# A change to a kernel

A Trainium2 kernel in raw Bass. Each change is traced through the code before it is run; then its result is given, and at the end why.

## The inputs

From the reference program:

~~~python
D_MODEL = 1024
BATCH = 1
SEQ = 128
DEPTH = 2
DEC_BATCH = 1
DEC_SEQ = 256
PAST_LEN = 128
GRID_W = 64
HEAD_DIM = 64
DIFF_HEADS = 4
GQA_HEADS = 8
GQA_KV_HEADS = 2
GQA_GROUP = GQA_HEADS // GQA_KV_HEADS
DIFF_WIDTH = DIFF_HEADS * 2 * HEAD_DIM
GQA_WIDTH = GQA_HEADS * HEAD_DIM
KV_WIDTH = GQA_KV_HEADS * HEAD_DIM
MIX_WIDTH = DIFF_WIDTH + GQA_WIDTH
IN_COLS = 3 * DIFF_WIDTH + GQA_WIDTH + 2 * KV_WIDTH
IN_SPLITS = (DIFF_WIDTH, 2 * DIFF_WIDTH, 3 * DIFF_WIDTH,
             3 * DIFF_WIDTH + GQA_WIDTH, 3 * DIFF_WIDTH + GQA_WIDTH + KV_WIDTH)
D_FF = 2816
N_EXPERTS = 8
TOP_K = 2
N_DENSE = (DEPTH + 1) // 2
N_MOE = DEPTH // 2
Q_BLOCK = 128
ROPE_THETA = 10000.0
EPS = 1e-6
DEEPNORM_ALPHA = (2 * DEPTH) ** 0.25
DEEPNORM_BETA = (8 * DEPTH) ** -0.25
kernel_name = "hybrid_diffusion_diffattn_gqa_moe_step"
~~~

The reference program's inputs, by name, type and shape:

~~~text
x_prompt: float32 [1, 128, 1024]
x_sample: float32 [1, 256, 1024]
cache_a_k: float32 [1, 2, 128, 4, 2, 64]
cache_a_v: float32 [1, 2, 128, 4, 128]
cache_b_k: float32 [1, 2, 128, 2, 64]
cache_b_v: float32 [1, 2, 128, 2, 64]
c: float32 [1, 1024]
c_ctx: float32 [1024]
w_ada: float32 [2, 1024, 6144]
b_ada: float32 [2, 6144]
w_in: float32 [2, 1024, 2304]
w_out: float32 [2, 1024, 1024]
diff_lambda: float32 [2, 4, 64]
diff_subln: float32 [2, 128]
qk_norm_gain: float32 [2, 2, 64]
ln_gain: float32 [2, 2, 1024]
ln_bias: float32 [2, 2, 1024]
w_ffn_gate: float32 [1, 1024, 2816]
w_ffn_up: float32 [1, 1024, 2816]
w_ffn_down: float32 [1, 2816, 1024]
w_router: float32 [1, 1024, 8]
w_moe_gate: float32 [1, 8, 1024, 2816]
w_moe_up: float32 [1, 8, 1024, 2816]
w_moe_down: float32 [1, 8, 2816, 1024]
~~~

## The kernel

This version passes the check below. Parts that the changes do not touch are left out, as marked.

~~~python
import math
from contextlib import ExitStack
import numpy as np
import concourse.bass as bass
from concourse import mybir
F32 = mybir.dt.float32
F32R = mybir.dt.float32r
I32 = mybir.dt.int32
ALU = mybir.AluOpType
ACT = mybir.ActivationFunctionType
AX = mybir.AxisListType.X
P = 128
# ... lines 13 to 15 left out
NT = 3
# ... lines 17 to 26 left out
NE = 8
# ... lines 28 to 67 left out
TABLE = 10
T_KIND, T_BASE, T_NEXT, T_ROW, T_EVEN, T_ODD = [TABLE * k for k in range(6)]
ROWS_MAX = 1248
STORES = 96
# ... lines 72 to 76 left out
def blocks_of(groups, tail, partner):
# ... lines 78 to 80 left out
    if partner:
        out.append((partner, P * groups + tail_tokens(tail), 2 * groups + (tail > 0), 1))
# ... lines 83 to 116 left out
SINGLES = [(0, 1, 0), (0, 2, 0), (1, 0, 0), (1, 1, 0), (1, 2, 0), (2, 0, 0), (2, 1, 0), (2, 2, 0), (3, 0, 0)]
VARIANTS = SINGLES + [(groups, tail, partner) for groups in (1, 2) for tail in range(3) for partner in (1, 2)]
# ... lines 119 to 156 left out
def build(nc, x_prompt, x_sample, cache_a_k, cache_a_v, cache_b_k, cache_b_v, c, c_ctx, w_ada,
# ... lines 158 to 161 left out
    with ctx:
# ... lines 163 to 226 left out
        ranks = sb("ranks", [P, 2, NE])
# ... lines 228 to 234 left out
        ahead_of = sb("ahead_of", [P, 2, NE])
        counted = sb("counted", [P, 4])
        alone = sb("alone", [P, 2, NE])
        table_f = sb("table_f", [P, 6, TABLE])
        sched = sb("sched", [P, 6 * TABLE], I32)
# ... lines 240 to 267 left out
        compared = small[:, 5 * NE * NE:7 * NE * NE].rearrange("p (n a e) -> p n a e", n=2, a=NE)
        in_turn = small[:, 7 * NE * NE:8 * NE * NE].rearrange("p (a e) -> p a e", a=NE)
        before = small[:, 8 * NE * NE:9 * NE * NE].rearrange("p (a e) -> p a e", a=NE)
# ... lines 271 to 362 left out
        rows_out = sem("rows_out")
# ... lines 364 to 430 left out
        def expert_loop(eng, at_top, run):
# ... lines 432 to 437 left out
            last = len(VARIANTS) - 1
            with nc.body(f"{name}_top", valid_engines=on):
                t = nc.snap(count, min_val=0, max_val=NE - 1)
                variant = eng.value_load(sched[0:1, bass.ds(t + T_KIND, 1)], min_val=0, max_val=last)
                def hint(lo, hi):
# ... lines 443 to 446 left out
                    with eng.If(variant < mid + 1):
                        hint(lo, mid)
                    with eng.If(variant > mid):
# ... lines 450 to 456 left out
            for k, (ng, tail, partner) in enumerate(VARIANTS):
                with nc.body(f"{name}_size{k}", valid_engines=on):
                    back = eng.mark_branch_hint_location()
                    top = NE - 2 if partner else NE - 1
                    run(nc.snap(count, min_val=0, max_val=top), ng, tail, partner)
                    nc.regs_alu(count, count, 2 if partner else 1, op=ALU.add)
# ... lines 463 to 468 left out
        def _(sp):
# ... lines 470 to 513 left out
            def experts_of(t):
                return [sp.value_load(sched[0:1, bass.ds(t + at, 1)], min_val=0, max_val=NE - 1)
# ... lines 516 to 527 left out
                then = experts_of(t + 1)
                for pos in range(RING):
                    freed(t, pos + GRANULES - RING)
                    load_granule(then, pos)
            now = experts_of(NE - 1)
            for pos in range(RING, GRANULES):
                freed(NE - 1, pos - RING)
                load_granule(now, pos)
            for i in range(NT):
                sp.wait_ge(out_ready[i], 1)
                dst = y_prompt[0] if i == 0 else y_sample[0][P * (i - 1):P * i, :]
                sp.dma_start(dst, x[:, i, :]).then_inc(y_stored, 16)
            sp.wait_ge(y_stored, 16 * NT)
        @block.gpsimd
        def _(pool):
            n_rstd = [0]
            def rstds(n, width):
                for _ in range(n):
                    n_rstd[0] += 1
                    pool.wait_ge(var_ready, n_rstd[0])
                    pool.tensor_tensor(rstd[:, 0:width], var_in[:, 0:width], neg_half[:, 0:width],
                                       ALU.pow).then_inc(rstd_ready, 1)
            def load_params(l):
                src = [(lam_in[:, :, :], diff_lambda[l].rearrange("a d -> (a d)").partition_broadcast(P)
                        .rearrange("p (a d) -> p a d", a=4)),
                       (subln[:, :], diff_subln[l].partition_broadcast(P)),
                       (qk_gain[:, :, :], qk_norm_gain[l].rearrange("a d -> (a d)").partition_broadcast(P)
                        .rearrange("p (a d) -> p a d", a=2)),
                       (cache_a[:, 0, :], cache_a_k[0, l].rearrange("t h c d -> t (h c d)")),
                       (cache_a[:, 1, :], cache_a_v[0, l].rearrange("t h d -> t (h d)")),
                       (cache_b[:, 0, :], cache_b_k[0, l].rearrange("t h d -> t (h d)")),
                       (cache_b[:, 1, :], cache_b_v[0, l].rearrange("t h d -> t (h d)"))]
                for dst, s in src:
                    pool.dma_start(dst, s).then_inc(params_loaded, 16)
            def load_ln(l, which):
                dst = ln_rows(2 * l + which)
                pool.dma_start(dst[0], ln_gain[l, which].partition_broadcast(P)).then_inc(ln_loaded, 16)
                pool.dma_start(dst[1], ln_bias[l, which].partition_broadcast(P)).then_inc(ln_loaded, 16)
            pool.memset(cond[:, :, :], 0.0).then_inc(pads_cleared, 1)
            pool.memset(bada[:, :], 0.0).then_inc(pads_cleared, 1)
            pool.dma_start(cond_raw[:, 0, :], c_ctx.rearrange("(p k) -> p k", k=KD)).then_inc(cond_loaded, 16)
            pool.dma_start(cond_raw[:, 1, :], c[0].rearrange("(p k) -> p k", k=KD)).then_inc(cond_loaded, 16)
            pool.wait_ge(pads_cleared, 2)
            pool.dma_start(bada[0:12, :], b_ada[0].rearrange("(j n) -> j n", n=512)).then_inc(bada_loaded, 16)
            pool.dma_start(cst[:, :], consts).then_inc(first_loaded, 16)
            pool.dma_start(x[:, 0, :], x_prompt[0]).then_inc(first_loaded, 16)
            pool.dma_start(x[:, 1:3, :], x_sample[0].rearrange("(i p) d -> p i d", p=P)).then_inc(first_loaded, 16)
            pool.dma_start(w_rt[:, :, :], w_router[0].rearrange("(k p) e -> p k e", p=P)).then_inc(router_loaded, 16)
            for l in range(DEPTH):
                if l == 0:
                    load_params(0)
                rstds(3, 8)
                rstds(3, 2)
                pool.wait_ge(post_done, 10 * l + 10)
                pool.wait_ge(qkv_copied, 15 * l + 15)
                pool.dma_start(new_a_k[0, l].rearrange("t h c d -> t (h c d)"), qkv[:, 0, AK:AV]).then_inc(stored, 16)
                pool.dma_start(new_a_v[0, l].rearrange("t h d -> t (h d)"), qkv[:, 0, AV:BQ]).then_inc(stored, 16)
                pool.dma_start(new_b_k[0, l].rearrange("t h d -> t (h d)"), qkv[:, 0, BK:BV]).then_inc(stored, 16)
                pool.dma_start(new_b_v[0, l].rearrange("t h d -> t (h d)"), qkv[:, 0, BV:COLS]).then_inc(stored, 16)
                rstds(3, 4)
                if l == 1:
                    for r0 in range(0, ROWS_MAX, P):
                        tall = min(P, ROWS_MAX - r0)
                        pool.dma_start(y_rows[r0:r0 + tall, :].rearrange("r (c f) -> r c f", f=P),
                                       cst[0:tall, C_ONES:C_ONES + P].unsqueeze(1).broadcast_to([tall, KD, P])
                                       ).then_inc(rows_cleared, 16)
                pool.wait_ge(oT_mm, 6 * l + 6)
                load_ln(l, 0)
                rstds(3, 1)
                pool.wait_ge(x_ready, 6 * l + 3)
                if l == 0:
                    pool.wait_ge(ada_mm, 12)
                    pool.dma_start(bada[0:12, :], b_ada[1].rearrange("(j n) -> j n", n=512)).then_inc(bada_loaded, 16)
                    pool.wait_ge(ada_expanded, 16)
                    load_ln(0, 1)
                    load_params(1)
                else:
                    pool.wait_ge(gather_mm, 16)
                if l == 0:
                    rstds(3, 1)
# ... lines 608 to 613 stand in the diff
                    pool.indirect_dma_start(dst[:, i, :], None, y_rows[0:ROWS_MAX, :],
                                            bass.IndirectOffsetOnAxis(ap=row_at[:, when, i:i + 1], axis=0)
                                            ).then_inc(landed[i], 16)
            for i in range(NT):
                n_rstd[0] += 1
                pool.wait_ge(var_ready, n_rstd[0])
                pool.tensor_tensor(rstd[:, i:i + 1], var_in[:, i:i + 1], neg_half[:, i:i + 1],
                                   ALU.pow).then_inc(rstd_ready, 1)
                if i == 0:
                    pool.wait_ge(ln_loaded, 128)
                    pool.wait_ge(normed, 1)
                    pool.tensor_tensor(x[:, 0, :], x[:, 0, :], ln_par_end[0], ALU.mult).then_inc(gained_0, 1)
            pool.wait_ge(gained_0, 1)
            pool.tensor_tensor(x[:, 0, :], x[:, 0, :], ln_par_end[1], ALU.add).then_inc(out_ready[0], 1)
            pool.wait_ge(stored, 16 * 4 * DEPTH)
        @block.scalar
        def _(act):
            def copy_ada_row(l, j):
                a = 12 * l + j
                act.wait_ge(ada_mm, a + 1)
                if j >= 10:
                    dst = gate2_rows[:, j - 10, :]
                    if l:
                        act.wait_ge(ada_expanded, 16)
                else:
                    dst = ada_row[:, :]
                    if a:
                        act.wait_ge(ada_expanded, 16 * l + ada_expands_before(j))
                act.activation(dst, ps[:, piece_bank(l, j), :], ACT.Copy).then_inc(ada_row_copied, 1)
            def split_proj_weight(l, h):
                k, value, _, hi = proj_half(l, h)
                act.wait_ge(gu_landed[gu_slot[k]], gu_value[k])
                if h == PROJ_HALVES - 1:
                    act.wait_ge(s_mm, UNITS * (l + 1))
                elif h >= 3:
                    if (h - 3) % 2 == 0:
                        act.wait_ge(proj_half_used, 5 * l + (h - 3) // 2 + 1)
                    else:
                        act.wait_ge(qkv_mm, 15 * l + 3 * ((h - 3) // 2) + 3)
                elif l:
                    act.wait_ge(out_mm, 6 * l)
                act.activation(hi, value, ACT.Copy).then_inc(weight_hi, 1)
            def split_ffn_weight(q):
                ch, part = divmod(q, 3)
                value, _, hi = ffn_part(q)
                if part < 2:
                    k = dense_gu + ch
                    act.wait_ge(gu_landed[gu_slot[k]], gu_value[k])
                    if ch >= 2:
                        act.wait_ge(gu_mm, NT * (ch - 1))
                else:
                    act.wait_ge(d_landed[ch % D_SLOTS], 16 * (ch // D_SLOTS + 1))
                    if ch >= 2:
                        act.wait_ge(chunk_done, ch - 1)
                act.activation(hi, value, ACT.Copy).then_inc(weight_hi, 1)
            def copy_columns(j):
                act.wait_ge(ada_expanded, 16 + j + 1)
                act.activation(mod[:, j // 2, 4 * (j % 2):4 * (j % 2) + 4, :],
                               ps[:, piece_bank(1, j), 0:8].rearrange("p (k a) -> p k a", a=2), ACT.Identity,
                               bias=cst[:, C_ONES:C_ONES + 1] if j >= 2 else 0.0).then_inc(ada_exp_copied, 1)
            def modulate_tile(l, i):
                cd = min(i, 1)
                s, hi = (0, proj_in_hi) if l else (1, ffn_in_hi)
                act.wait_ge(x_turned, NT * l + i + 1)
                act.wait_ge(ada_exp_copied, 20 if l else 12)
                for kc in range(KD):
                    src = ps[:, 2 * i + kc // 4, P * (kc % 4):P * (kc % 4) + P]
                    ins = act.activation(hT[:, kc, P * i:P * i + P], src, ACT.Identity, bias=mod[:, 2 * s, kc, cd:cd + 1],
                                         scale=mod[:, 2 * s + 1, kc, cd:cd + 1])
                ins.then_inc(modulated, 1)
                act.wait_ge(modulated, NT * l + i + 1)
                act.activation(hi[:, :, P * i:P * i + P], hT[:, :, P * i:P * i + P], ACT.Copy).then_inc(input_hi, 1)
            def modulate(l, which):
                h = l
                hi = None if which else proj_in_hi
                for kc in range(KD):
                    if kc % 2:
                        if hi is not None:
                            act.wait_ge(hT_dve, 4 * h + kc // 2 + 1)
                            act.activation(hi[:, kc, :], hT[:, kc, :], ACT.Copy).then_inc(input_hi, 1)
# ... lines 694 to 856 left out
            act.wait_ge(sched_ready, 1).then_inc(rows_out, STORES)
            act.wait_ge(sched_ready, 1).then_inc(y_act, HELD)
            def expert(t, ng, tail, partner):
                turns = 2 if partner else 1
                s0 = t * STEPS + DENSE
                blocks = blocks_of(ng, tail, partner)
                steps = steps_of(blocks, partner > 0)
                _, ends = ends_of(steps, blocks)
                w = P * ng + tail_tokens(tail)
                if partner:
                    wp = tail_tokens(partner)
                    base1 = act.value_load(sched[0:1, bass.ds(t + (T_BASE + 1), 1)], min_val=0, max_val=SLOTS_PADDED - wp)
                if w > P:
                    base0 = act.value_load(sched[0:1, bass.ds(t + T_BASE, 1)], min_val=0, max_val=SLOTS_PADDED - w)
                if w > P or partner:
# ... lines 872 to 874 left out
                    if partner:
# ... lines 876 to 898 left out
                base2 = act.value_load(sched[0:1, bass.ds(t + T_NEXT, 1)], min_val=0, max_val=SLOTS_PADDED - P)
                act.activation(hT[:, :, 0:P], hT_all[:, :, bass.ds(base2, P)], ACT.Copy).then_inc(hTg_act, turns)
                rows = [act.value_load(sched[0:1, bass.ds(t + (T_ROW + role), 1)], min_val=0, max_val=ROWS_MAX)
                        for role in range(turns)]
                y0 = t * HELD + HELD * (turns - 1)
                act.wait_ge(rows_out, t * STORES + STORES)
# ... lines 905 to 920 left out
                left = STORES * turns
                for b, (kind, _, _, role) in enumerate(blocks):
# ... lines 923 to 925 left out
                    for c in range(P // tall):
                        act.dma_start(y_rows[bass.ds(row, tall), wide * c:wide * c + wide],
                                      y_sb[tall * c:tall * c + tall, b, wide * c:wide * c + wide]).then_inc(rows_out, 16)
                        left -= 16
                if left:
                    act.wait_ge(y_act, t * HELD + HELD * (turns + 1)).then_inc(rows_out, left)
# ... lines 932 to 937 left out
        def _(dve):
            chain = [0]
            n_rstd = [0]
            def link(ins):
                chain[0] += 1
                ins.then_inc(dve_step, 1)
                dve.wait_ge(dve_step, chain[0])
# ... lines 945 to 1227 left out
            for i in range(NT):
                other = logit[:, i, :].unsqueeze(1).broadcast_to([P, NE, NE])
                own = logit[:, i, :].unsqueeze(2).broadcast_to([P, NE, NE])
                dve.tensor_tensor(pr3[:, i], other, own, ALU.is_gt)
# ... lines 1232 to 1240 left out
            dve.tensor_scalar(chosen[:, :, :], place[:, :, :], 1.5, None, ALU.is_lt).then_inc(chosen_ready, 1)
# ... lines 1242 to 1249 left out
                k = HALF_ORDER[n]
                dve.wait_ge(hTok_hi, n + 1)
                dve.tensor_tensor(h_lo[:, k // 2, 512 * (k % 2):512 * (k % 2) + 512], ps[:, 1 + k, :],
                                  h_hi[:, k // 2, 512 * (k % 2):512 * (k % 2) + 512].bitcast(F32),
                                  ALU.subtract).then_inc(hTok_lo, 1)
            def gathered(m):
                dve.wait_ge(gather_mm, m + 1)
                dve.tensor_copy(hT_all[:, m % KD, HALF_SLOTS * (m // KD):HALF_SLOTS * (m // KD) + HALF_SLOTS],
                                ps[:, GATHER_BANKS[m % 4], 0:HALF_SLOTS]).then_inc(gather_dve, 1)
            for n in range(3):
                rows_rest(n)
            dve.wait_ge(prefix_mm, 1)
            levels = pairs[:, 0, 0:88].rearrange("p (e n) -> p e n", e=NE)
            link(dve.tensor_tensor(levels, ps[:, 0, 64:64 + NE].unsqueeze(2).broadcast_to([P, NE, 11]),
                                   cst[:, C_LEVEL:C_LEVEL + 11].unsqueeze(1).broadcast_to([P, NE, 11]), ALU.is_gt))
            link(dve.tensor_reduce(size[:, :], levels, AX, ALU.add))
            link(dve.tensor_scalar(size[:, :], size[:, :], 1.0, None, ALU.add))
            low3 = pairs[:, 1, 0:64].rearrange("p (e f) -> p e f", e=NE)
            link(dve.tensor_tensor(low3, size[:, :].unsqueeze(1).broadcast_to([P, NE, NE]),
                                   low.rearrange("p (e f) -> p e f", e=NE), ALU.mult))
            link(dve.tensor_reduce(base[:, :], low3, AX, ALU.add))
            link(dve.tensor_scalar(base[:, :], base[:, :], 32.0, None, ALU.mult))
            link(dve.scalar_tensor_tensor(out=slot_of[:, :, :], in0=ps[:, 0, 32:32 + NT * NE].rearrange("p (i e) -> p i e", i=NT),
                                          scalar=1.0, in1=base[:, :].unsqueeze(1).broadcast_to([P, NT, NE]),
                                          op0=ALU.add, op1=ALU.add))
            link(dve.tensor_tensor(slot_of[:, :, :], slot_of[:, :, :], chosen[:, :, :], ALU.mult))
            dve.tensor_reduce(where[:, :, 0:1].rearrange("p i a -> p (i a)"), slot_of[:, :, :], AX, ALU.add)
            link(dve.tensor_reduce(where[:, :, 1:2].rearrange("p i a -> p (i a)"), slot_of[:, :, :], AX, ALU.max))
            link(dve.tensor_tensor(where[:, :, 0:1], where[:, :, 0:1], where[:, :, 1:2], ALU.subtract))
            dve.tensor_scalar(where[:, :, 0:2], where[:, :, 0:2], -1.0, None, ALU.add).then_inc(where_ready, 1)
            dve.wait_ge(where_ready, 1)
            dve.wait_ge(hTok_mm, 6)
            for hf in range(2):
                iota = cst[:, C_IOTA:C_IOTA + HALF_SLOTS]
                if hf:
                    link(dve.tensor_scalar(where2[:, :, :], where[:, :, 0:2], -float(HALF_SLOTS), None, ALU.add))
                at = where2 if hf else where
                for i in range(NT):
                    ins = dve.tensor_scalar(pick_first[:, i, :], iota, at[:, i, 0:1], None, ALU.is_equal)
                link(ins)
                for i in range(NT):
                    ins = dve.scalar_tensor_tensor(out=pick[:, i, HALF_SLOTS * hf:HALF_SLOTS * hf + HALF_SLOTS], in0=iota,
                                                   scalar=at[:, i, 1:2], in1=pick_first[:, i, :],
                                                   op0=ALU.is_equal, op1=ALU.add)
                ins.then_inc(pick_ready, 1)
                dve.wait_ge(pick_ready, hf + 1)
                if hf == 0:
                    for n in range(3, 6):
                        rows_rest(n)
            gathered(1)
            gathered(3)
            some = cst[:, C_ORDER:C_ORDER + NE]
            order_of = cst[:, C_ORDER + NE:C_ORDER + 2 * NE]
            link(dve.tensor_scalar(groups[:, :], size[:, :], 2.5, None, ALU.is_gt))
            for g in range(2, 4):
                link(dve.scalar_tensor_tensor(out=groups[:, :], in0=size[:, :], scalar=4 * g - 1.5, in1=groups[:, :],
                                              op0=ALU.is_gt, op1=ALU.add))
            link(dve.scalar_tensor_tensor(out=size[:, :], in0=groups[:, :], scalar=-4.0, in1=size[:, :],
                                          op0=ALU.mult, op1=ALU.add))
            link(dve.tensor_scalar(size[:, :], size[:, :], 0.0, -1.0, ALU.max, ALU.add))
            link(dve.scalar_tensor_tensor(out=padded[:, :], in0=groups[:, :], scalar=4.0, in1=size[:, :],
                                          op0=ALU.mult, op1=ALU.add))
            link(dve.tensor_scalar(padded[:, :], padded[:, :], 32.0, 32.0, ALU.mult, ALU.add))
            link(dve.scalar_tensor_tensor(out=size[:, :], in0=groups[:, :], scalar=3.0, in1=size[:, :],
                                          op0=ALU.mult, op1=ALU.add))
            dve.tensor_copy(stacked[:, 0, :], base[:, :])
            dve.tensor_copy(stacked[:, 2, :], size[:, :])
            dve.tensor_copy(stacked[:, 3, :], order_of)
            dve.memset(ordered[:, :, :], 0.0)
            dve.memset(table_f[:, :, :], 0.0)
            dve.memset(hT_all[:, :, SLOTS:SLOTS_PADDED], 0.0).then_inc(slots_cleared, 1)
            gathered(5)
            large, little = wanted[:, 0, :], wanted[:, 1, :]
            dve.scalar_tensor_tensor(out=little, in0=size[:, :], scalar=1.5, in1=some, op0=ALU.is_lt, op1=ALU.mult)
            dve.scalar_tensor_tensor(out=ranks[:, 1, :], in0=size[:, :], scalar=-8.0, in1=order_of, op0=ALU.mult,
                                     op1=ALU.subtract)
            dve.scalar_tensor_tensor(out=ranks[:, 0, :], in0=size[:, :], scalar=8.0, in1=order_of, op0=ALU.mult,
                                     op1=ALU.subtract)
            link(dve.scalar_tensor_tensor(out=large, in0=size[:, :], scalar=1.5, in1=some, op0=ALU.is_gt, op1=ALU.mult))
            link(dve.scalar_tensor_tensor(out=large, in0=size[:, :], scalar=7.5, in1=large, op0=ALU.is_lt, op1=ALU.mult))
# ... lines 1330 to 1337 stand in the diff
            link(dve.tensor_reduce(ahead_of[:, :, :], compared, AX, ALU.add))
            gathered(7)
            rest, rest_turn = alone[:, 0, :], alone[:, 1, :]
# ... lines 1341 to 1364 stand in the diff
                                   rest_turn.unsqueeze(2).broadcast_to([P, NE, NE]), ALU.is_lt))
            link(dve.tensor_tensor(before, before, padded[:, :].unsqueeze(1).broadcast_to([P, NE, NE]), ALU.mult))
            link(dve.tensor_reduce(stacked[:, 1, :], before, AX, ALU.add))
            link(dve.tensor_tensor(turned, stacked[:, :, :].unsqueeze(2).broadcast_to([P, 5, NE, NE]),
                                   in_turn.unsqueeze(1).broadcast_to([P, 5, NE, NE]), ALU.mult))
            gathered(11)
            link(dve.tensor_reduce(ordered[:, :, 0:NE], turned, AX, ALU.add))
            base_t, row_t, kind_t, expert_t = [ordered[:, q, :] for q in range(4)]
            leads = ordered[:, 4, 0:NE]
            kind_f, base_f, next_f, rows_f, even_f, odd_f = [table_f[:, q, :] for q in range(6)]
            dve.tensor_tensor(kind_f[:, 0:NE], kind_t[:, 0:NE], kind_t[:, 1:NE + 1], ALU.add)
            dve.tensor_tensor(next_f[:, 0:NE], base_t[:, 2:NE + 2], base_t[:, 1:NE + 1], ALU.subtract)
            dve.tensor_tensor(odd_f[:, 0:NE], expert_t[:, 1:NE + 1], expert_t[:, 0:NE], ALU.subtract)
            dve.tensor_copy(base_f[:, 0:NE], base_t[:, 0:NE])
            dve.tensor_copy(even_f[:, 0:NE], expert_t[:, 0:NE])
            link(dve.tensor_copy(rows_f[:, 0:NE], row_t[:, 0:NE]))
            gathered(13)
            link(dve.scalar_tensor_tensor(out=kind_f[:, 0:NE], in0=kind_f[:, 0:NE], scalar=5.0, in1=leads,
                                          op0=ALU.add, op1=ALU.mult))
            dve.tensor_tensor(kind_f[:, 0:NE], kind_f[:, 0:NE], kind_t[:, 0:NE], ALU.add)
            dve.tensor_tensor(next_f[:, 0:NE], next_f[:, 0:NE], leads, ALU.mult)
            link(dve.tensor_tensor(alone[:, 0, :], odd_f[:, 0:NE], leads, ALU.mult))
            dve.tensor_tensor(next_f[:, 0:NE], next_f[:, 0:NE], base_t[:, 1:NE + 1], ALU.add)
            link(dve.tensor_tensor(odd_f[:, 0:NE], expert_t[:, 0:NE], alone[:, 0, :], ALU.add))
            link(dve.tensor_tensor(odd_f[:, 1:NE], odd_f[:, 1:NE], alone[:, 0, 0:NE - 1], ALU.subtract))
            dve.tensor_copy(sched[:, :], table_f[:, :, :].rearrange("p a n -> p (a n)")).then_inc(sched_ready, 1)
            gathered(15)
            link(dve.tensor_tensor(row_base[:, 0, :], stacked[:, 1, :], base[:, :], ALU.subtract))
            link(dve.tensor_tensor(row_of[:, :, :], slot_of[:, :, :],
                                   row_base[:, 0, :].unsqueeze(1).broadcast_to([P, NT, NE]), ALU.add))
            link(dve.tensor_tensor(row_of[:, :, :], row_of[:, :, :], chosen[:, :, :], ALU.mult))
            dve.tensor_reduce(row_f[:, 0, :], row_of[:, :, :], AX, ALU.add)
            link(dve.tensor_reduce(row_f[:, 1, :], row_of[:, :, :], AX, ALU.max))
            is_last = pairs[:, 0, 0:NT * NE].rearrange("p (i e) -> p i e", i=NT)
            dve.tensor_tensor(row_f[:, 0, :], row_f[:, 0, :], row_f[:, 1, :], ALU.subtract)
            link(dve.tensor_tensor(is_last, row_of[:, :, :], row_f[:, 1, :].unsqueeze(2).broadcast_to([P, NT, NE]),
                                   ALU.is_equal))
            link(dve.tensor_tensor(is_last, is_last, gates[:, :, :], ALU.mult))
            dve.tensor_reduce(row_gate[:, 1, :], is_last, AX, ALU.add)
            link(dve.tensor_tensor(gates[:, :, :], gates[:, :, :], is_last, ALU.subtract))
            dve.tensor_reduce(row_gate[:, 0, :], gates[:, :, :], AX, ALU.add)
            link(dve.tensor_scalar(row_f[:, :, :], row_f[:, :, :], -1.0, None, ALU.add))
            dve.tensor_copy(row_at[:, :, :], row_f[:, :, :]).then_inc(rows_placed, 1)
            dve.wait_ge(slots_cleared, 1)
            dve.wait_ge(gather_dve, 8)
            dve.wait_ge(gather_act, 8)
            dve.wait_ge(sched_ready, 1).then_inc(y_dve, HELD)
            dve.wait_ge(rows_placed, 1)
            def fold(i):
                dve.wait_ge(early_landed[i], 16)
                dve.scalar_tensor_tensor(out=early_rows[:, i, :], in0=early_rows[:, i, :], scalar=row_gate[:, 0, i:i + 1],
                                         in1=gate[:, min(i, 1), :], op0=ALU.mult, op1=ALU.mult).then_inc(folded, 1)
                dve.wait_ge(folded, 2 * i + 1)
                dve.scalar_tensor_tensor(out=x[:, i, :], in0=x[:, i, :], scalar=ALPHA, in1=early_rows[:, i, :],
                                         op0=ALU.mult, op1=ALU.add).then_inc(folded, 1)
            def expert(t, ng, tail, partner):
                turns = 2 if partner else 1
                s0 = t * STEPS + DENSE
                blocks = blocks_of(ng, tail, partner)
                steps = steps_of(blocks, partner > 0)
                _, ends = ends_of(steps, blocks)
                w = P * ng + tail_tokens(tail)
                if partner:
                    wp = tail_tokens(partner)
                    base1 = dve.value_load(sched[0:1, bass.ds(t + (T_BASE + 1), 1)], min_val=0, max_val=SLOTS_PADDED - wp)
                if w > P:
                    base0 = dve.value_load(sched[0:1, bass.ds(t + T_BASE, 1)], min_val=0, max_val=SLOTS_PADDED - w)
                if w > P or partner:
                    dve.wait_ge(gu_mm, s0)
                    if w > P:
                        ins = dve.tensor_copy(hT[:, 4:8, P:w], hT_all[:, 4:8, bass.ds(base0 + P, w - P)])
                    if partner:
                        ins = dve.tensor_copy(hT[:, 4:8, w:w + wp], hT_all[:, 4:8, bass.ds(base1, wp)])
                    ins.then_inc(hTg_rest_dve, turns)
                else:
                    dve.wait_ge(gu_mm, s0).then_inc(hTg_rest_dve, 1)
                for k, (_, _, sc, b, _) in enumerate(steps):
                    rows, f = step_shape(sc, blocks[b][0])
                    dve.wait_ge(sil_ready, s0 + (k + 1))
                    dve.tensor_tensor(hid_e[0:rows, k % 2, 0:f], hid_e[0:rows, k % 2, 0:f],
                                      ps[0:rows, 6 + k % 2, f:2 * f], ALU.mult).then_inc(
                                          hid_ready, 1 if k < len(steps) - 1 else 1 + turns * STEPS - len(steps))
                    if 3 <= k <= 5 and not partner:
                        with dve.If(t == NE - 1):
                            fold(k - 3)
                y0 = t * HELD + HELD * (turns - 1)
                dve.wait_ge(rows_out, t * STORES + STORES)
                for n, k in enumerate(sorted(ends)):
                    b = ends[k]
                    kind, _, bank, _ = blocks[b]
                    count = 1 if n < len(blocks) - 1 else turns * HELD - len(blocks) + 1
                    dve.wait_ge(y_mm, y0 + (n + 1))
                    if kind == 0:
                        ins = dve.tensor_copy(y_sb[:, b, 512:1024], ps[:, bank + 1, :])
                    elif kind == 2:
                        ins = dve.tensor_copy(y_sb[64:128, b, 512:1024], ps[64:128, bank, :])
                    else:
                        for c in range(2, 4):
# ... lines 1463 to 1468 stand in the diff
                link(dve.scalar_tensor_tensor(out=late_rows[:, i, :], in0=late_rows[:, i, :],
                                              scalar=row_gate[:, 1, i:i + 1], in1=gate[:, min(i, 1), :],
                                              op0=ALU.mult, op1=ALU.mult))
            def variance(i):
                link(dve.tensor_tensor(x[:, i, :], x[:, i, :], late_rows[:, i, :], ALU.add))
                for a in range(2):
                    ins = dve.bn_stats(stats[:, a, :], x[:, i, 512 * a:512 * a + 512])
                link(ins)
                link(dve.bn_aggr(mv_end[:, i, :], stats[:, :, :]))
                dve.tensor_scalar(var_in[:, i:i + 1], mv_end[:, i, 1:2], 1.0, EPS, ALU.mult, ALU.add).then_inc(var_ready, 1)
            def shift_of(i):
                n_rstd[0] += 1
                dve.wait_ge(rstd_ready, n_rstd[0])
                dve.scalar_tensor_tensor(out=shift[:, i:i + 1], in0=mv_end[:, i, 0:1], scalar=-1.0, in1=rstd[:, i:i + 1],
                                         op0=ALU.mult, op1=ALU.mult).then_inc(shift_ready, 1)
            def gain_and_bias(i):
                dve.wait_ge(normed, i + 1)
                link(dve.tensor_tensor(x[:, i, :], x[:, i, :], ln_par_end[0], ALU.mult))
                dve.tensor_tensor(x[:, i, :], x[:, i, :], ln_par_end[1], ALU.add).then_inc(out_ready[i], 1)
            dve.wait_ge(ln_loaded, 128)
            dve.wait_ge(folded, 2 * NT)
            last_rows(0)
            variance(0)
            last_rows(1)
            shift_of(0)
            variance(1)
            last_rows(2)
            shift_of(1)
            variance(2)
            gain_and_bias(1)
            shift_of(2)
            gain_and_bias(2)
        @block.tensor
        def _(pe):
            def ada_rows(l, j, k, chunks=range(KD)):
                a = 12 * l + j
                if chunks[0] == 0:
                    pe.wait_ge(gu_landed[gu_slot[k]], gu_value[k])
                    if l and j < 2:
                        pe.wait_ge(var_ready, 13)
                    elif l and j < 4:
                        pe.wait_ge(hidT_rest, DENSE)
                    elif a:
                        pe.wait_ge(ada_row_copied, a)
                        pe.wait_ge(ada_exp_copied, 16 * l + ada_expands_before(j))
                w = piece_view(k)
                for kc in chunks:
                    g = CT * (kc % 4)
                    pe.matmul(ps[g:g + CT, piece_bank(l, j), :], cond[:, kc, :], w[:, kc, :], start=(kc < 4),
                              stop=(kc >= 4 and kc < KD - 1))
                if chunks[-1] == KD - 1:
                    pe.matmul(ps[3 * CT:3 * CT + 2, piece_bank(l, j), :], cst[:, C_PIECE + 2 * j:C_PIECE + 2 * j + 2], bada[:, :],
                              start=False, stop=True).then_inc(ada_mm, 1)
            def ada_expand(l, k):
                if k < 4 or 8 <= k < 12:
                    j = k if k < 4 else k - 2
                    pe.wait_ge(ada_row_copied, 12 * l + j + 1)
                    for q in range(4):
                        ins = pe.matmul(ps[:, piece_bank(l, j), 2 * q:2 * q + 2], ada_row[:, P * q:P * q + P],
                                        cst[:, C_PART:C_PART + 2], start=True, stop=True)
                else:
                    half, cd = k % 4 // 2, k % 2
                    if k < 8:
                        pe.wait_ge(ada_row_copied, 12 * l + 4 + half + 1)
                        row = ada_row[:, :]
                    else:
                        pe.wait_ge(ada_row_copied, 12 * l + 12)
                        row = gate2_rows[:, half, :]
                    if k < 12 or l:
                        pe.wait_ge(ada_exp_copied, 16 * l + (k if k < 13 else k - 1))
                    ins = pe.matmul(ps[:, 7 if k < 12 else 6 + k % 2 if l else k % 4, :], cst[:, C_SEL + P * cd:C_SEL + P * cd + P], row,
                                    start=True, stop=True)
                ins.then_inc(ada_expanded, 1)
            def turn_x_tile(l, i):
                pe.wait_ge(x_ready, NT * l + i + 1)
                if l and i == 0:
                    pe.wait_ge(ada_exp_copied, 18)
                for kc in range(KD):
                    ins = pe.transpose(ps[:, 2 * i + kc // 4, P * (kc % 4):P * (kc % 4) + P], x[:, i, P * kc:P * kc + P], ident)
                ins.then_inc(x_turned, 1)
# ... lines 1549 to 1578 left out
            def project_half(l, h, banks, before, done):
# ... lines 1580 to 1584 left out
                for i in range(NT):
                    before(i)
# ... lines 1587 to 1835 left out
            def expert(t, ng, tail, partner):
                turns = 2 if partner else 1
                s0 = t * STEPS + DENSE
                blocks = blocks_of(ng, tail, partner)
                steps = steps_of(blocks, partner > 0)
# ... lines 1841 to 1897 left out
                def down_of(k):
# ... lines 1899 to 1930 left out
                    if sc == NSUPER - 1 and n_super < len(supers_of(partner > 0)) - 1 and ends_granule(k, 0):
                        ins.then_inc(y_mm, HELD)
                    if partner and k == max(ends):
                        ins.then_inc(y_mm, HELD)
                    elif k in ends and not partner:
                        ins.then_inc(y_mm, 1 if k < max(ends) else HELD - len(blocks) + 1)
                pe.wait_ge(hTg_act, t + 1)
                for k in range(len(steps) + 1):
                    if k == 1 and (ng * P + tail_tokens(tail) > P or partner):
# ... lines 1940 to 1977 left out
~~~

## The check

Each version is built for the chip and then run in the instruction-level simulator with its race detector on. The run must end, and the outputs must be finite and agree with the reference within bounds. A version can fail by a data race, a semaphore race, a deadlock, NaN or inf, wrong values, a read of memory that it has not written, or a refusal by the build. The simulator fills memory that was never written with NaN and refuses most reads of bytes that still belong to an earlier tile.

## Change 1, to the kernel above

~~~diff
--- before.py
+++ after.py
@@ -608,6 +608,9 @@
                 else:
                     load_ln(1, 1)
             pool.wait_ge(rows_placed, 1)
+            before_last = pool.value_load(sched[0:1, T_KIND + NE - 2:T_KIND + NE - 1], min_val=0, max_val=len(VARIANTS) - 1)
+            with pool.If(before_last >= len(SINGLES)):
+                pool.wait_ge(rows_out, STORES * (NE + 1))
             for when, dst, landed in ((0, early_rows, early_landed), (1, late_rows, late_landed)):
                 pool.wait_ge(rows_out, STORES * (NE + when))
                 for i in range(NT):
@@ -1330,8 +1333,7 @@
             dve.tensor_reduce(counted[:, 0:2], wanted[:, :, :], AX, ALU.add)
             link(dve.tensor_tensor(compared, ranks[:, :, :].unsqueeze(2).broadcast_to([P, 2, NE, NE]),
                                    ranks[:, :, :].unsqueeze(3).broadcast_to([P, 2, NE, NE]), ALU.is_gt))
-            dve.tensor_copy(before, compared[:, 1, :, :])
-            link(dve.tensor_scalar(counted[:, 0:1], counted[:, 0:1], -1.0, 0.0, ALU.add, ALU.max))
+            link(dve.tensor_copy(before, compared[:, 1, :, :]))
             link(dve.tensor_tensor(compared, compared, wanted[:, :, :].unsqueeze(2).broadcast_to([P, 2, NE, NE]),
                                    ALU.mult))
             dve.tensor_tensor(counted[:, 2:3], counted[:, 0:1], counted[:, 1:2], ALU.min)
@@ -1341,24 +1343,27 @@
             link(dve.scalar_tensor_tensor(out=wanted[:, :, :], in0=ahead_of[:, :, :], scalar=counted[:, 2:3],
                                           in1=wanted[:, :, :], op0=ALU.is_lt, op1=ALU.mult))
             dve.tensor_copy(stacked[:, 4, :], large)
-            dve.tensor_scalar(counted[:, 3:4], counted[:, 2:3], 2.5, None, ALU.is_lt)
             link(dve.tensor_tensor(rest, some, large, ALU.subtract))
+            dve.tensor_scalar(counted[:, 0:1], counted[:, 2:3], -2.0, 2.0, ALU.mult, ALU.add)
+            dve.tensor_scalar(counted[:, 3:4], counted[:, 2:3], 2.0, 1.0, ALU.mult, ALU.add)
             link(dve.tensor_tensor(rest, rest, little, ALU.subtract))
             link(dve.tensor_tensor(in_turn, rest.unsqueeze(1).broadcast_to([P, NE, NE]), before, ALU.mult))
-            link(dve.tensor_scalar(counted[:, 0:1], counted[:, 3:4], -8.0, 9.0, ALU.mult, ALU.add))
+            dve.tensor_scalar(counted[:, 0:1], counted[:, 0:1], 0.0, None, ALU.min)
             link(dve.tensor_reduce(rest_turn, in_turn, AX, ALU.add))
-            dve.tensor_scalar(ranks[:, 0, :], rest_turn, counted[:, 0:1], counted[:, 2:3], ALU.add, ALU.min)
-            dve.tensor_scalar(rest_turn, rest_turn, 1.0, None, ALU.add)
-            link(dve.tensor_scalar(counted[:, 3:4], counted[:, 3:4], 2.0, None, ALU.add))
+            dve.tensor_scalar(ranks[:, 0, :], rest_turn, 0.5, counted[:, 0:1], ALU.is_lt, ALU.mult)
+            dve.tensor_scalar(rest_turn, rest_turn, counted[:, 3:4], None, ALU.add)
+            link(dve.tensor_scalar(ranks[:, 1, :], ahead_of[:, 0, :], 0.5, 1.0, ALU.is_gt, ALU.add))
             gathered(9)
-            link(dve.scalar_tensor_tensor(out=rest_turn, in0=ranks[:, 0, :], scalar=2.0, in1=rest_turn, op0=ALU.mult,
-                                          op1=ALU.add))
-            dve.tensor_scalar(ahead_of[:, :, :], ahead_of[:, :, :], counted[:, 3:4], 1.0, ALU.mult, ALU.add)
+            link(dve.tensor_tensor(rest_turn, rest_turn, ranks[:, 0, :], ALU.add))
+            dve.scalar_tensor_tensor(out=ahead_of[:, 0, :], in0=ahead_of[:, 0, :], scalar=2.0, in1=ranks[:, 1, :],
+                                     op0=ALU.mult, op1=ALU.add)
+            dve.tensor_scalar(ranks[:, 0, :], ahead_of[:, 1, :], 0.5, 2.0, ALU.is_gt, ALU.add)
             link(dve.tensor_tensor(rest_turn, rest_turn, rest, ALU.mult))
+            link(dve.scalar_tensor_tensor(out=ahead_of[:, 1, :], in0=ahead_of[:, 1, :], scalar=2.0, in1=ranks[:, 0, :],
+                                          op0=ALU.mult, op1=ALU.add))
             link(dve.tensor_tensor(ahead_of[:, :, :], ahead_of[:, :, :], wanted[:, :, :], ALU.mult))
-            dve.tensor_tensor(little, little, ahead_of[:, 0, :], ALU.add)
             link(dve.tensor_tensor(rest_turn, rest_turn, ahead_of[:, 1, :], ALU.add))
-            link(dve.tensor_tensor(rest_turn, rest_turn, little, ALU.add))
+            link(dve.tensor_tensor(rest_turn, rest_turn, ahead_of[:, 0, :], ALU.add))
             dve.tensor_tensor(in_turn, rest_turn.unsqueeze(1).broadcast_to([P, NE, NE]),
                               order_of.unsqueeze(2).broadcast_to([P, NE, NE]), ALU.is_equal)
             link(dve.tensor_tensor(before, rest_turn.unsqueeze(1).broadcast_to([P, NE, NE]),
@@ -1463,6 +1468,10 @@
                             ins = dve.tensor_copy(y_sb[32 * c:32 * c + 32, b, 256 * c:256 * c + 256],
                                                   ps[32 * c:32 * c + 32, bank, 0:256])
                     ins.then_inc(y_dve, count)
+                if partner:
+                    with dve.If(t == NE - 2):
+                        for i in range(NT):
+                            fold(i)
             expert_loop(dve, lambda t, variant: None, expert)
             def last_rows(i):
                 dve.wait_ge(late_landed[i], 16)
~~~

### Trace

1. The diff, in order.
- Pool: after `rows_placed`, reads `sched` at T_KIND+6 and, under an `If`, waits for `rows_out` ≥ 96·9 = 864.
- DVE: drops the clamp `counted[0] = max(counted[0]-1, 0)` and links the copy to `before`.
- DVE: new turn arithmetic in `counted[0]`, `counted[3]`, `ranks[0]`, `ranks[1]`, `rest_turn` and `ahead_of`; `little` is no longer added to.
- DVE expert body: a pair at t = NE-2 runs `fold(0..2)` after its copies.

2. Does the Pool read `sched` too early? `sched` is written by the `tensor_copy` that increments `sched_ready`. `rows_placed` is incremented by a much later DVE instruction, after several `link` waits. The VectorE queue is strict FIFO. A wait or an explicit drain is still required for same-engine visibility on VectorE; the chained `dve_step` waits supply it here, and the increment on the final copy carries it across engines. The slice is `[0:1, 6:7]`, inside 60 columns. It is an int32 SBUF read and legal for Pool. No later write of `sched` is printed.

3. Which value does it read? For a leader the kind is `5*(sum)` plus terms, so ≥ 9 when the entry leads a pair: kinds (2,0) give (2+0+5)·1... The printed code must be taken exactly: `(kind_f + 5.0) * leads`, then `+ kind_t`. Kinds 2 and 0 give 7+2 = 9; kinds 2 and 1 give 8+2 = 10; kinds 3 and 0 give 8+3 = 11. VARIANTS index 9 is (1,0,1), 10 is (1,0,2), 11 is (1,1,1). A non-leader keeps kind 0 to 8. So `>= len(SINGLES)` (9) is true exactly when t=6 leads a pair.

4. Is the `rows_out` threshold reachable? ACT starts it with 96. A single adds 96, and a pair adds 192 through `left = STORES * turns`. After all eight experts it stands at 96+768 = 864 = 96·9. With a last pair, 768 could be met by part of its stores, so the early gather needs 864, and the new wait asks for it. With a last single, 768 is the end of t=6 as before.

5. Can the new `fold` deadlock? It waits on `early_landed[i]`, which needs 864 when the last turn is a pair. Those stores need that pair's `y_dve`, and the DVE increments it before the `fold`. ACT does not wait on `folded` in the printed lines. The single-only fold is under `not partner` and t == 7, so each `folded` count (1 to 6) is made once. The cycle does not exist. Operands match the old `fold`.

6. Hazards in the new arithmetic.
- `counted[0]` and `counted[3]` read `counted[2]`, finished before the linked reduce into `ahead_of`. They overwrite `counted[0]`, whose last reader was the `min`, also finished.
- `min(counted[0], 0)` comes after two links. Its result is covered by the link on the `rest_turn` reduce.
- `ranks[0]` reads `rest_turn` and `counted[0]`, both complete. The linked `ranks[1]` covers the in-place add to `rest_turn` for what follows.
- `rest_turn + ranks[0]` is linked before `ranks[0]` is reused for the little partners.
- `ahead_of[0]` and the new `ranks[0]` are covered by the link on `rest_turn * rest`, and `ahead_of[1]` is linked before the multiply by `wanted`.
- The linked copy to `before` precedes the in-place multiply of `compared`.
No read-after-write is left open. All operands are fp32 SBUF, and the pointer scalars are `[P,1]`.

7. Turn values, with n = `counted[2]`. Rest expert r gets 2n+1+r, and r=0 also gets min(2-2n, 0). A leader of rank a gets 2a+1+(a>0); its partner gets one more.
- n=0: rest 1..8.
- n=1: pair 1,2; rest 3,4,...,8.
- n=2: pair 1,2; rest 3; pair 4,5; rest 6,7,8.
- n=3: pair 1,2; rest 3; pair 4,5; pair 6,7; rest 8.
All four are permutations of 1..8. The last turn is a single and the start is as intended.

8. n=4 needs `large` = 4 and `little` = 4, and the removed clamp held n to 3 there. Now the pairs get 1,2; 4,5; 6,7; 8,9, and no rest expert exists to fill 3. The match against `order_of` (its constants are left out, but the passing arithmetic also fills 1..8) then finds nobody for turn 3 and drops turn 9. Entry t=2 becomes a phantom with base 0. Entry t=7 becomes a leader: for kind 2 it forms (2+0+5)·1+2 = 9, a pair variant. Its `nc.snap(count, max_val=top)` has top = 6 with count 7. That would give an out-of-range register value or wrong rows. The new t == NE-2 hooks, meant for this case, would not even match, since the leaders sit at t = 0, 3, 5, 7.

9. Does the checked input reach n=4? There are 384 tokens with TOP_K 2, so 768 assignments and a mean of 96 per expert. `little` means at most 64 tokens: level sizes 1 and 2 map to kinds 0 and 1, and size 3 becomes a full group. `large` means 65 or more tokens and kind below 8. Exactly four of each is possible but is one split among several, for example 5/3, 6/2 or 3/5. The printed lines do not show the router data. Nothing printed decides it.

10. With n ≤ 3, what else changes? If 1 ≤ `large` ≤ `little`, one more pair is formed than before, using already built variants. `top` = 6 holds, since leaders are at t = 0, 3, 5. `padded`, and so the row total, does not depend on the order. Early rows never lie in the last turn, which is a single, so the gather at 768 remains right. For n=3 the partner at t=6 has kind 0 or 1, so the Pool `If` is skipped properly.

11. Pool `If` and `value_load` use forms that other engines use, and the `If` body holds only a wait. Whether the builder has any objection on Pool is not visible. The static index and bounds 0..20 match the variant range.

12. Weighing. Synchronisation and arithmetic close for n = 0..3. The one real fault is the hole at turn 3 for n=4, and it bites only if the input splits exactly 4/4. That would show as an out-of-range value or wrong numbers. The riskiest new access is the Pool read of `sched`, closed by `pool.wait_ge(rows_placed, 1)`. The forecast is a pass, with the data-dependent 4/4 case as the reservation.

Verdict before the run: it passes the check (chance of passing: 66 in 100).

### Result

The version passed the check.

## Why change 1 passed

A near version failed with a semaphore race:

~~~text
SemaphoreRace: Pool (I-994) waits for semaphore $194 rows_out >= 768, which can be met by Activation (I-2065) (incremented it to 96), Activation (I-2503) (incremented it to 112), Activation (I-2508) (incremented it to 128), Activation (I-2509) (incremented it to 192), Activation (I-6831) (incremented it to 208), Activation (I-6838) (incremented it to 224), Activation (I-6845) (incremented it to 240), Activation (I-6850) (incremented it to 256), Activation (I-6855) (incremented it to 272), Activation (I-6860) (incremented it to 288), Activation (I-6865) (incremented it to 304), Activation (I-6870) (incremented it to 320), Activation (I-6875) (incremented it to 336), Activation (I-6880) (incre [cut]
~~~

From that version to this one:

~~~diff
--- before.py
+++ after.py
@@ -609,4 +609,7 @@
                     load_ln(1, 1)
             pool.wait_ge(rows_placed, 1)
+            before_last = pool.value_load(sched[0:1, T_KIND + NE - 2:T_KIND + NE - 1], min_val=0, max_val=len(VARIANTS) - 1)
+            with pool.If(before_last >= len(SINGLES)):
+                pool.wait_ge(rows_out, STORES * (NE + 1))
             for when, dst, landed in ((0, early_rows, early_landed), (1, late_rows, late_landed)):
                 pool.wait_ge(rows_out, STORES * (NE + when))
~~~

The riskiest place is a schedule whose last turn is a pair. ACT starts the stores of `t == NE - 2` after `act.wait_ge(rows_out, t * STORES + STORES)`, at 672. The pair then raises `rows_out` by 192 to 864, in DMA increments of 16 plus any remainder `left`. The count 768 falls inside the pair, so `pool.wait_ge(rows_out, STORES * (NE + when))` with `when` = 0 can be met by different, mutually unordered stores. The message shows the Pool wait for 768 failing this way; its list is cut, so the pair at t = 6 is likely.

The fix is the `pool.If(before_last >= len(SINGLES))` body, which waits for 864, the total after all eight experts. The later 768 wait then cannot be decided by a partial pair. If the last turn is a single, ACT itself waits for 768 before that turn's stores, so the skipped branch is sound.

The kernel before the change kept `counted[:, 0:1]` one lower and used another order, which likely kept a pair out of the last turn. The DVE `fold` at `t == NE - 2` covers the missing t = 7 body. The rule comes from the message: a wait that different increments can meet is a semaphore race when an increment it did not count is ordered neither after the wait nor after the increments it counted. The DMA skill page adds that an intermediate count does not tell which bytes have landed.

On a chip. No chip run of this version is shown, and a pass in the simulator leaves that open.

The trace in hindsight. The forecast was right. Step 4 named the decisive 864 wait, but later steps denied its case.

Steps 7 and 10, "The last turn is a single" and "the Pool `If` is skipped properly", are likely false. The Pool lines alone turned the race into a pass, so t = 6 very likely led a pair. Step 7's "permutations of 1..8" and step 10's "leaders are at t = 0, 3, 5" and "Early rows never lie in the last turn" likely fall with them.

Step 8, "Entry t=2 becomes a phantom" and "would not even match", rests on the left-out `order_of` and `some`. The message's 96, 112, 128, 192 shows a single at t = 0. This fits one expert masked by `some` at turn 0 and seven at turns 1 to 7: n is at most 3, with leaders at t = 1, 4, 6. Steps 9 and 12 carry the same 4/4 doubt, likely impossible under that layout.

To carry over. When a schedule change lets a paired turn come last, check every consumer's semaphore threshold against the counts inside the pair, and do not fix the order from constants that are left out.
